# A change to a kernel

A Trainium2 kernel in raw Bass. Each change is traced through the code before it is run; then its result is given, and at the end why.

## The inputs

From the reference program:

~~~python
D_MODEL = 1024
BATCH = 1
SEQ = 256
DEPTH = 1
DEC_BATCH = 1
DEC_SEQ = 1024
PAST_LEN = 128
MIX_WIDTH = D_MODEL
ATTN_WIDTH = MIX_WIDTH // 2
FOURIER_WIDTH = MIX_WIDTH - ATTN_WIDTH
N_ATTN_HEADS = 4
ATTN_HEAD_V = ATTN_WIDTH // N_ATTN_HEADS
ATTN_HEAD_QK = ATTN_HEAD_V // 2
N_FOURIER_GROUPS = 4
FOURIER_GROUP = FOURIER_WIDTH // N_FOURIER_GROUPS
IN_PROJ_WIDTH = 3 * ATTN_WIDTH + FOURIER_WIDTH
Q_BLOCK = 128
PEER_HEADS = 8
PEER_N_KEYS = 128
PEER_N_EXPERTS = PEER_N_KEYS * PEER_N_KEYS
PEER_QUERY_DIM = 128
PEER_HALF = PEER_QUERY_DIM // 2
PEER_TOPK = 16
TOKEN_BLOCK = 128
LN_EPS = 1e-5
RMS_EPS = 1e-5
DEEPNORM_ALPHA = (2 * DEPTH) ** 0.25
DEEPNORM_BETA = (8 * DEPTH) ** -0.25
kernel_name = 'hybrid_diffattn_fnet_peer_encoder'
_drawn_inputs = setup_inputs
def setup_inputs(seed: int = 0) -> dict:
    key = jax.random.key(seed)
    ks = jax.random.split(key, 24)
    f32 = jnp.float32
    def nrm(k, shape, scale):
        return jax.random.normal(k, shape, f32) * scale
    col_scale = jnp.concatenate([jnp.ones((2 * ATTN_WIDTH,), f32),
                                 jnp.full((ATTN_WIDTH + FOURIER_WIDTH,), DEEPNORM_BETA, f32)])
    return {
        'x_prompt': nrm(ks[0], (BATCH, SEQ, D_MODEL), 1.0),
        'x_sample': nrm(ks[1], (DEC_BATCH, DEC_SEQ, D_MODEL), 1.0),
        'ln_in_g': 1.0 + nrm(ks[2], (D_MODEL,), 0.02),
        'ln_in_b': nrm(ks[3], (D_MODEL,), 0.02),
        'w_in': nrm(ks[4], (DEPTH, D_MODEL, IN_PROJ_WIDTH), D_MODEL ** -0.5) * col_scale,
        'lambda_q1': nrm(ks[5], (DEPTH, ATTN_HEAD_QK), 0.1),
        'lambda_k1': nrm(ks[6], (DEPTH, ATTN_HEAD_QK), 0.1),
        'lambda_q2': nrm(ks[7], (DEPTH, ATTN_HEAD_QK), 0.1),
        'lambda_k2': nrm(ks[8], (DEPTH, ATTN_HEAD_QK), 0.1),
        'subln_g': 1.0 + nrm(ks[9], (DEPTH, ATTN_HEAD_V), 0.02),
        'w_fourier': nrm(ks[10], (DEPTH, N_FOURIER_GROUPS, FOURIER_GROUP, FOURIER_GROUP),
                         FOURIER_GROUP ** -0.5 * DEEPNORM_BETA),
        'b_fourier': nrm(ks[11], (DEPTH, N_FOURIER_GROUPS, FOURIER_GROUP), 0.02),
        'w_out': nrm(ks[12], (DEPTH, MIX_WIDTH, D_MODEL), MIX_WIDTH ** -0.5 * DEEPNORM_BETA),
        'ln1_g': 1.0 + nrm(ks[13], (DEPTH, D_MODEL), 0.02),
        'ln1_b': nrm(ks[14], (DEPTH, D_MODEL), 0.02),
        'peer_wq': nrm(ks[15], (DEPTH, D_MODEL, PEER_HEADS * PEER_QUERY_DIM), D_MODEL ** -0.5),
        'peer_subkeys': nrm(ks[16], (DEPTH, PEER_HEADS, 2, PEER_N_KEYS, PEER_HALF), PEER_HALF ** -0.5),
        'peer_u': nrm(ks[17], (DEPTH, PEER_N_EXPERTS, D_MODEL), D_MODEL ** -0.5),
        'peer_v': nrm(ks[18], (DEPTH, PEER_N_EXPERTS, D_MODEL), DEEPNORM_BETA),
        'ln2_g': 1.0 + nrm(ks[19], (DEPTH, D_MODEL), 0.02),
        'ln2_b': nrm(ks[20], (DEPTH, D_MODEL), 0.02),
    }
def setup_inputs(seed=0):
    import zlib
    import numpy as np
    out = dict(_drawn_inputs(seed))
    spreads = {}
    factors = {}
    for name, (base, spread) in spreads.items():
        noise = np.random.default_rng([zlib.crc32(name.encode()), seed]).standard_normal(out[name].shape)
        drawn = base * np.exp(spread * noise) if base else spread * noise
        out[name] = __import__('jax').numpy.asarray(drawn.astype(out[name].dtype))
    for name, factor in factors.items():
        out[name] = (out[name] * factor).astype(out[name].dtype)
    return out
~~~

## The kernel

This version passes the check below. Parts that the changes do not touch are left out, as marked.

~~~python
from collections import namedtuple
from contextlib import ExitStack
import numpy as np
import concourse.bass as bass
from concourse import mybir
F32 = mybir.dt.float32
U32 = mybir.dt.uint32
F32R = mybir.dt.float32r
BF16 = mybir.dt.bfloat16
ALU = mybir.AluOpType
ACT = mybir.ActivationFunctionType
AX = mybir.AxisListType
P = 128
D = 1024
DC = D // P
S_PROMPT, S_SAMPLE = 256, 1024
NT = (S_PROMPT + S_SAMPLE) // P
T = NT * P
H = 4
HF = 4
DQK = 64
PH = 8
NK = 128
TOPK = 16
NSLOT = PH * TOPK
EPS = 1e-5
ALPHA = 2.0 ** 0.25
LAMBDA_INIT = 0.8 - 0.6
OUT_SCALE = 1.0 - LAMBDA_INIT
SLOPES = [2.0 ** (-8.0 * (h + 1) / H) for h in range(H)]
BATCHES = [(0, S_PROMPT // P), (S_PROMPT // P, S_SAMPLE // P)]
NT_P = S_PROMPT // P
DIST_W = 2 * S_SAMPLE - P
RING = 8
NG_P, NG_S = 2, 3
NG = NG_P + NG_S
RING_P = 8
KEPT = 4
FILL_BEFORE, FILL_UNIT, FILL_HALF = 216, 2, 4
FILL_BESIDE = 28
ACTS_AT_UNIT = 20
FILL_TRUNK = FILL_BEFORE + FILL_UNIT * (32 - 2)
assert FILL_BEFORE + ACTS_AT_UNIT * FILL_UNIT == NG_P * 128
ND = NT - NG
TD = ND * P
HN = TD // 2
ROUND = 4
NR = NK // ROUND
U_SLOTS = 3
NH = 2
HELD = range(NG - NH, NG)
HALF_AT = [0, 6, 12, 17, 22, 27, 32]
PIECES, GATES_A, GATES_B = 35, 25, 34
PIECES_AT = [7] * 5 + [0] + [6] * 5 + [5]
HELD_AT = [0, 6]
RING_1 = 5
PHASE_2 = (NH - 1) * 2 * NSLOT
assert NR == HALF_AT[-1] and sum(PIECES_AT) == NH * PIECES and len(PIECES_AT) <= NR
GB_T = 4
NB = P // GB_T
SCORES_AT, LOAD_AT, EXP_AT = 16, 18, 26
ROWS = [(2, 3)] * (NT - NG - 1) + [(1, 4)]
assert RING == RING_P and 2 * HN == TD and 2 * NSLOT % RING_P == 0
WIDE_A, NARROW_B = 4, 4
NCAND = WIDE_A * TOPK + (TOPK - WIDE_A) * NARROW_B
assert all(a < WIDE_A or b < NARROW_B for a in range(TOPK) for b in range(TOPK) if (a + 1) * (b + 1) <= TOPK)
NEG = -3.0e38
DVE_ORDER = ("p 1 1 1 1 1 1 g0 1 l0 1 1 1 u3 g1 v0 l1 1 1 v1 g2 v2 l2 v3 u4 1 1 g3 1 l3 1 u5 1 1 u6 1 1 "
             "a0 a1 1 1 a2 1 1 1 a3 *")
Scratch = namedtuple("Scratch", "scur cand pick vals idf pabf iab eidf posu pshift pquot iu which")
def token_blocks():
    return [(a, min(a + 512, T)) for a in range(0, T, 512)]
QUERY_BLOCKS = [(a, a + 2) for a in range(0, NT, 2)]
def build(nc, x, ln_g, ln_b, w_in, lq1, lk1, lq2, lk2, subln_g, w_f, b_f, w_out, ln1_g, ln1_b,
          wq, skt, pu, ut, pv, ln2_g, ln2_b, dft_sample, dft_prompt, dft_chan, gates, kept, held, out):
    ctx = ExitStack()
    with ctx:
        origin = (nc.sbuf_base + 31) // 32 * 32
        def sb(name, at, cols, dt=F32):
            assert origin + 4 * (at + cols) <= nc.sbuf_usable_end
            return nc.alloc_sbuf_tensor_at(name, [P, cols], dt, offset=origin + 4 * at)
        def sem(name):
            return ctx.enter_context(nc.semaphore(name))
        BIG, XLN, QK, WB, GB, SM = 0, 20480, 30720, 40960, 49152, 51200
        big = sb("big", BIG, NT * 2 * D)
        xln = sb("xln", XLN, NT * D)
        qk = sb("qk", QK, DC * T)
        wbuf = sb("wbuf", WB, 8 * D)
        gb = sb("gb", GB, 2 * D)
        ident = sb("ident", SM, P)
        idx_sb = sb("idx_sb", SM + P, NG * P, U32)
        small = sb("small", SM + (NG + 1) * P, 1240)
        ah_sb, al_sb = sb("ah_sb", BIG, 4 * TD, F32R), sb("al_sb", BIG + 4 * TD, 4 * TD, F32R)
        peer_sb = sb("peer_sb", BIG + 8 * TD, 2 * D)
        x_at = BIG + 8 * D
        assert 8 * TD + 2 * D <= 8 * D
        xh_sb, xl_sb = sb("xh_sb", x_at, DC * TD, F32R), sb("xl_sb", x_at + DC * TD, DC * TD, F32R)
        assert x_at >= BIG + 8 * D and x_at + 2 * DC * TD <= XLN
        vh_sb, vl_sb = sb("vh_sb", QK, 4 * D, F32R), sb("vl_sb", QK + 4 * D, 4 * D, F32R)
        v_raw = sb("v_raw", QK + 4 * D, 4 * D)
        u_at = (WB, QK + 8 * D, BIG + 18 * D)
        uh_sb = [sb(f"uh_sb{k}", a, D, F32R) for k, a in enumerate(u_at)]
        ul_sb = [sb(f"ul_sb{k}", a + D, D, F32R) for k, a in enumerate(u_at)]
        u_raw = [sb(f"u_raw{k}", a + D, D) for k, a in enumerate(u_at)]
        gate_sb = sb("gate_sb", WB + 2 * D, 3 * TD)
        late_sb = sb("late_sb", WB + 2 * D + 3 * TD, 5 * D)
        look_at = WB + 2 * D + 3 * TD + 2 * D
        look_sb = sb("look_sb", look_at, GB + 2 * D - NG_S * NSLOT - look_at)
        assert x_at + 2 * DC * TD <= BIG + 18 * D
        vf = big[:, DC * T:].rearrange("p (t n) -> p t n", t=NT)
        xn = xln[:, :].rearrange("p (t n) -> p t n", t=NT)
        xtb = [big[:, 0:2 * D].rearrange("p (c t) -> p c t", c=DC), big[:, 2 * D:10 * D].rearrange("p (c t) -> p c t", c=DC)]
        qkb = [qk[:, 0:2 * D].rearrange("p (c t) -> p c t", c=DC), qk[:, 2 * D:10 * D].rearrange("p (c t) -> p c t", c=DC)]
        w_vf_p = big[:, 12 * D:20 * D].rearrange("p (m c n) -> p m c n", m=2, c=DC)
        w_out_p = big[:, 2 * D:10 * D].rearrange("p (c n) -> p c n", c=DC)
        wq_p = big[:, 12 * D:20 * D].rearrange("p (m c n) -> p m c n", m=8, c=DC)
        w8 = wbuf[:, :].rearrange("p (m c n) -> p m c n", m=8, c=DC)
        w2 = wbuf[:, :].rearrange("p (m c n) -> p m c n", m=2, c=DC)
# ... lines 119 to 121 left out
        def early(cols):
            a = early_at[0]
            early_at[0] += cols
            assert early_at[0] <= 10 * D
            return qk[:, a:a + cols]
        def consts(flat):
            return (flat[:, 0:P], flat[:, P:2 * P], flat[:, 2 * P:2 * P + HF * P].rearrange("p (g e) -> p g e", g=HF),
                    flat[:, 6 * P:6 * P + HF])
        four_c = [consts(early(6 * P + 8)), consts(gb)]
        trigb = [gb[:, :].rearrange("p (k g s) -> p k g s", k=2, g=HF),
                 big[:, 2 * D:6 * D].rearrange("p (k g s) -> p k g s", k=2, g=HF)]
        ztb = [early(2 * S_PROMPT).rearrange("p (b s) -> p b s", b=2), gb[:, D:2 * D].rearrange("p (b s) -> p b s", b=2)]
        dft_p = early(4 * S_PROMPT).rearrange("p (k c s) -> p k c s", k=2, c=2)
# ... lines 135 to 147 left out
        def sm(cols):
            a = n_small[0]
            n_small[0] += cols
            assert n_small[0] <= 1240
            return small[:, a:a + cols]
# ... lines 153 to 174 left out
        def wk(cols):
            a = at[0]
            at[0] += cols
            assert at[0] <= 8 * D
            return big[:, 12 * D + a:12 * D + a + cols]
        late_at = [0]
        def lk(cols):
            a = late_at[0]
            late_at[0] += cols
            assert look_at + late_at[0] <= GB + 2 * D - NG_S * NSLOT
            return look_sb[:, a:a + cols]
# ... lines 186 to 203 left out
        iab = pre.iab
        hot = big[:, 10 * D:12 * D].rearrange("p (w b n) -> p w b n", w=2, b=8)
        slot_t = wk(3 * P).rearrange("p (w t) -> p w t", w=3)
        xq = wk(3 * NSLOT).bitcast(BF16).rearrange("p (q c s) -> p q c s", q=3, c=2)
        sq = pre.pquot[:, 0:2, :]
        stack = wk(4 * NSLOT).bitcast(BF16).rearrange("p (r c s) -> p r c s", r=4, c=2)
        ident_h = wk(P // 2).bitcast(BF16)
        tab = big[:, 8 * D:10 * D].bitcast(BF16).rearrange("p (g k n) -> p g k n", g=8, k=4)
        hot_flat = hot.rearrange("p w b n -> p (w b n)")
        val, digit1, digit0 = (hot_flat[:, k * NK:(k + 1) * NK] for k in range(3))
        pick32 = hot_flat[:, 3 * NK:3 * NK + 32]
        idx = idx_sb[:, 0:NG * P].rearrange("p (t s) -> p t s", t=NG)
        fixed_p = [big[:, 0:D], big[:, D:2 * D], qk[:, 0:D], qk[:, D:2 * D]]
        ring_trunk = fixed_p + [xn[:, NT - KEPT + k, :] for k in range(KEPT)]
        ring_late = fixed_p + [big[:, (16 + k) * D:(17 + k) * D] for k in range(KEPT)]
        assert len(ring_trunk) == len(ring_late) == RING_P
        def row_p(n):
            return (ring_trunk if n < FILL_TRUNK else ring_late)[n % RING_P]
        act_p, coef_p, gact_p, gates_p = (big[:, 10 * D + 2 * k * NSLOT:10 * D + 2 * (k + 1) * NSLOT]
                                          .rearrange("p (t s) -> p t s", t=NG_P) for k in range(4))
        sum_p = big[:, 11 * D:12 * D]
        spread = [wbuf[:, :].rearrange("p (j t) -> p j t", j=NK), big[:, 0:8 * D].rearrange("p (j t) -> p j t", j=NK)]
        xh = xh_sb[:, :].rearrange("p (c t) -> p c t", c=DC)
        xl = xl_sb[:, :].rearrange("p (c t) -> p c t", c=DC)
        ah = ah_sb[:, :].rearrange("p (e t) -> p e t", e=ROUND)
        al = al_sb[:, :].rearrange("p (e t) -> p e t", e=ROUND)
        uh = [u[:, :].rearrange("p (c i) -> p c i", c=DC) for u in uh_sb]
        ul = [u[:, :].rearrange("p (c i) -> p c i", c=DC) for u in ul_sb]
        vh = vh_sb[:, :].rearrange("p (e d) -> p e d", e=ROUND)
        vl = vl_sb[:, :].rearrange("p (e d) -> p e d", e=ROUND)
        vr = v_raw[:, :].rearrange("p (e d) -> p e d", e=ROUND)
        g_in_two = [gate_sb[:, 0:TD], big[:, 8 * TD + 2 * D:9 * TD + 2 * D]]
        hid = [gate_sb[:, TD:2 * TD], gate_sb[:, 2 * TD:3 * TD]]
        act, coef, gact = (big[:, 9 * TD + 2 * D + k * NSLOT:9 * TD + 2 * D + (k + 1) * NSLOT] for k in range(3))
        assert 9 * TD + 2 * D + 3 * NSLOT <= 8 * D
        ring = [peer_sb[:, 0:D], xn[:, 0, :], xn[:, 1, :]] + [late_sb[:, k * D:(k + 1) * D] for k in range(5)]
        assert len(ring) == RING
        xcur = peer_sb[:, D:2 * D]
        gates_g = gb[:, 2 * D - NG_S * NSLOT:2 * D].rearrange("p (t s) -> p t s", t=NG_S)
        staged = [big[:, (2 + 2 * k) * D:(4 + 2 * k) * D] for k in range(NH)]
        gains_p = (big[:, 8 * D:9 * D], big[:, 9 * D:10 * D])
        gains_s = (wbuf[:, 0:D], wbuf[:, D:2 * D])
        twin = [ctx.enter_context(nc.psum_tensor(f"twin{b}", [P, 1024], F32)) for b in range(4)]
        wide = twin[2:]
        acc = [twin[2], twin[3], twin[0], twin[1], twin[2]]
        assert len(acc) == ND
        act_psum = [t[:, :].rearrange("p (h n) -> p h n", h=2) for t in twin[:2]]
        def bank(n):
            return twin[n // 2][:, 512 * (n % 2):512 * (n % 2) + 512]
        def score_bank(t, c):
            return bank(4 * t + c if t < NT_P else (6 if t <= NG + 1 else 2) + c % 2)
        x_in = [sem(f"x_in{t}") for t in range(NT)]
        gain_in = [sem(f"gain_in{k}") for k in range(3)]
        block_in = [sem(f"block_in{m}") for m in range(8)]
        w_vf_in = [sem(f"w_vf_in{m}") for m in range(2)]
        dft_in = [sem(f"dft_in{k}") for k in range(2)]
        four_in = sem("four_in")
        lam_in = sem("lam_in")
        w_out_in = sem("w_out_in")
        sk_in = sem("sk_in")
        const_done = sem("const_done")
        dve_chain = sem("dve_chain")
        var_done = sem("var_done")
        std_done = sem("std_done")
        ln_in_done = sem("ln_in_done")
        xt_mm, xt_ev = sem("xt_mm"), sem("xt_ev")
        qk_mm, qk_ev = sem("qk_mm"), sem("qk_ev")
        vf_mm, vf_ev = sem("vf_mm"), sem("vf_ev")
        dft_mm, dft_ev = sem("dft_mm"), sem("dft_ev")
        z_mm, z_ev = sem("z_mm"), sem("z_ev")
        f_mm, f_ev = sem("f_mm"), sem("f_ev")
        lam_dots, lam_exp = sem("lam_dots"), sem("lam_exp")
        s_mm, biased, exped, diffed = sem("s_mm"), sem("biased"), sem("exped"), sem("diffed")
# ... lines 277 to 282 left out
        wq_mm, wq_ev = sem("wq_mm"), sem("wq_ev")
        sc_mm, sc_ev = sem("sc_mm"), sem("sc_ev")
        iota_done = sem("iota_done")
        sc_cur = sem("sc_cur")
# ... lines 287 to 298 left out
        v_in = [sem(f"v_in{e}") for e in range(ROUND)]
        held_out, held_in = sem("held_out"), sem("held_in")
        g_in = [sem(f"g_in{e}") for e in range(2)]
        uh_done, ul_done = sem("uh_done"), sem("ul_done")
# ... lines 303 to 323 left out
        def turn_of(t):
            return t if t < NG - NH else t - NH
        def items_of(q):
            h = max(k for k in range(2 * NG_S) if HALF_AT[k] <= q)
            mine = range(HALF_AT[h], HALF_AT[h + 1])
            pieces = [PIECES_AT[r] if r < len(PIECES_AT) else 0 for r in range(NR)]
            total = NSLOT + sum(pieces[r] for r in mine)
            ends = [total * (r + 1 - mine[0]) // len(mine) - sum(pieces[mine[0]:r + 1]) for r in mine]
            first = ends[q - mine[0] - 1] if q > mine[0] else 0
            slots = [("slot", h * NSLOT + n) for n in range(first, ends[q - mine[0]])]
            looks = [("look", sum(pieces[:q]) + n) for n in range(pieces[q])]
            if q < HALF_AT[1] and HELD[0] == NT_P:
                return looks + slots
            both = sorted([((k + 0.5) / len(x), x[k]) for x in (slots, looks) for k in range(len(x))])
            return [what for _, what in both]
        def round_of(piece):
            return next(r for r in range(NR) if sum(PIECES_AT[:r + 1]) > piece)
        @block.sync
        def _(sp):
# ... lines 343 to 345 left out
            def load_consts(b):
                cc, scn, wf, bf = four_c[b]
                sp.dma_start(cc, dft_chan[0]).then_inc(four_in, 16)
                sp.dma_start(scn, dft_chan[1]).then_inc(four_in, 16)
                sp.dma_start(wf, w_f.rearrange("g c e -> c g e")).then_inc(four_in, 16)
                sp.dma_start(bf, b_f.rearrange("g e -> e g"), allow_slow_non_contiguous=True).then_inc(four_in, 16)
            def load_gains(k, g, b):
                sp.dma_start(g_row, g.partition_broadcast(P)).then_inc(gain_in[k], 16)
                sp.dma_start(b_row, b.partition_broadcast(P)).then_inc(gain_in[k], 16)
# ... lines 355 to 364 left out
            for k in range(2):
                sp.dma_start(dft_p[:, k], dft_prompt[k].rearrange("(c p) s -> p c s", p=P)).then_inc(dft_in[k], 16)
            for a, v in enumerate((lq1, lk1, lq2, lk2)):
                sp.dma_start(lam4[:, a, :], v.partition_broadcast(P)).then_inc(lam_in, 16)
            sp.dma_start(sub_g, subln_g.partition_broadcast(P)).then_inc(lam_in, 16)
# ... lines 370 to 377 left out
            load_gains(1, ln1_g, ln1_b)
            sp.wait_ge(xt_ev, 2 * NT)
            for k in range(KEPT):
                sp.dma_start(kept[k * P:(k + 1) * P, :], xn[:, NT - KEPT + k, :]).then_inc(kept_out, 16)
            for m in range(2):
                sp.wait_ge(qk_mm, 8 + 8 * (m + 1))
                sp.dma_start(w2[:, m], w_in_v[:, :, D + 512 * m:D + 512 * (m + 1)]).then_inc(w_vf_in[m], 16)
            sp.wait_ge(x1_done, NT_P)
            load_consts(1)
            for n in (1, 2):
                for k in range(2):
                    if n == 1:
                        sp.wait_ge(vf_mm, 2 * NT_P + (NT - NT_P) * (k + 1))
                    else:
                        sp.wait_ge(dft_mm, 2 * HF * (n - 1) + HF * (k + 1))
                    sp.dma_start(w2[:, k], dft_sample[k].rearrange("(c p) s -> p c s", p=P)[
                        :, :, 512 * (n - 1):512 * n]).then_inc(dft_in[k], 16)
            sp.wait_ge(f_mm, 3 * HF)
            sp.wait_ge(f_ev, 3 * HF)
            load_gains(1, ln1_g, ln1_b)
            sp.wait_ge(pv_mm, NT * H)
            sp.wait_ge(diffed, NT * H)
            sp.dma_start(wfull, w_out_v).then_inc(w_out_in, 16)
            for k in range(RING_P - KEPT, RING_P):
                sp.wait_ge(row_used_p[k], len(range(k, FILL_TRUNK, RING_P)))
            sp.wait_ge(kept_out, 16 * KEPT)
            for k in range(KEPT):
                sp.dma_start(xn[:, NT - KEPT + k, :], kept[k * P:(k + 1) * P, :]).then_inc(x_in[NT - KEPT + k], 16)
            sp.wait_ge(wo_mm, 2 * NT)
            for m in range(8):
                sp.dma_start(w8[:, m], wq_v[:, :, m * P:(m + 1) * P]).then_inc(block_in[m], 16)
            sp.wait_ge(x1_done, NT)
            sp.dma_start(skb[1], skt.rearrange("c d h n -> (c d) h n")).then_inc(sk_in, 16)
            sp.wait_ge(wq_mm, 8 * len(QUERY_BLOCKS))
            for rows, v in zip(gains_p, (ln2_g, ln2_b)):
                sp.dma_start(rows, v.partition_broadcast(P)).then_inc(gain_in[2], 16)
            for k, t in enumerate(HELD):
                sp.wait_ge(sc_ev, 4 * t + 4)
                sp.dma_start(held[k], staged[k]).then_inc(held_out, 16)
            for t in range(NT_P):
                sp.wait_ge(y_done, t + 1)
                sp.dma_start(out[t * P:(t + 1) * P, :], xn[:, t, :]).then_inc(y_out, 16)
            g_by_i = gates.rearrange("j i t -> i j t")
            for m in range(2):
                sp.sem_inc(g_out[m], 16)
            def store_gates(i, m):
                sp.wait_ge(g_ev, i * NB + (NB // 2 * (m + 1) + 4))
                sp.dma_start(g_by_i[:, :, bass.ds(i * P + 64 * m, 64)], spread[m]).then_inc(g_out[m], 16)
            with sp.Fori(0, ND - 1) as i:
                for m in range(2):
                    store_gates(i, m)
            store_gates(ND - 1, 0)
            v_by_j = pv.rearrange("(i j) d -> j i d", j=NK)
            def load_u(c):
                if c >= U_SLOTS:
                    sp.wait_ge(h_mm, c - U_SLOTS + 1)
                sp.dma_start(u_raw[c % U_SLOTS][:, :], ut[c]).then_inc(u_in[c % U_SLOTS], 16)
            def load_gates(c):
                if c >= 2:
                    sp.wait_ge(gated, c - 1)
                sp.dma_start(g_in_two[c % 2], gates[c]).then_inc(g_in[c % 2], 16)
            def load_v(q, e):
                if q:
                    sp.wait_ge(y_mm, q * ND)
                sp.dma_start(vr[:, e, :], v_by_j[q * ROUND + e]).then_inc(v_in[e], 16)
            def load_held(k):
                if k:
                    sp.wait_ge(retrieved, NT - NH + k)
                sp.dma_start(look.scur.rearrange("p r n -> p (r n)"), held[k]).then_inc(held_in, 16)
            sp.wait_ge(g_out[0], 16 * (ND + 1))
            load_u(0)
            sp.wait_ge(sc_ev, 4 * NT)
            load_u(1)
            sp.wait_ge(held_out, 16 * NH)
            load_held(0)
            for e in range(ROUND):
# ... lines 454 to 460 left out
            for q in range(NR):
                for e in range(ROUND):
                    if q:
                        load_v(q, e)
                for n in range(1, NH):
                    if q == HELD_AT[n]:
                        load_held(n)
                for k in range(ROUND):
# ... lines 469 to 480 left out
        def _(pool):
# ... lines 482 to 485 left out
            def distances_of(b):
                pool.iota(distb[b], pattern=[[-1, dist_w[b]]], base=BATCHES[b][1] * P - P, channel_multiplier=1,
                          allow_small_or_imprecise_dtypes=True).then_inc(iota_done, 1)
            def options(which):
                pool.iota(which, pattern=[[1, TOPK], [0, PH]], base=0, channel_multiplier=0,
                          allow_small_or_imprecise_dtypes=True).then_inc(iota_done, 1)
# ... lines 492 to 496 left out
            for n in range(2 * NG_P * NSLOT):
                v, t, c = n // (NG_P * NSLOT), n // NSLOT % NG_P, n % NSLOT
                if n == FILL_BEFORE:
                    pool.wait_ge(dft_mm, 3 * 2 * HF)
                    distances_of(1)
                if v == 0 and c == 0:
                    pool.wait_ge(retrieved, t + 1)
                    pool.sem_inc(slots_free, 1)
                if n == 2:
                    pool.wait_ge(sc_ev, 4 * NT_P)
                    pool.sem_inc(slots_free, 1)
                if n == RING_P - KEPT:
# ... lines 509 to 527 left out
            def then(ins):
                made[0] += 1
                ins.then_inc(tab_step, 1)
                pool.wait_ge(tab_step, made[0])
# ... lines 532 to 554 left out
            def hot_tile(i, rows):
                pool.wait_ge(turn_ev, i + 1)
                for b in range(NB):
                    pool.wait_ge(g_mm, i * NB + b + 1)
                    pool.sem_inc(slots_free, 1)
                    for k in range(rows):
                        t = GB_T * b + k
                        last = pool.tensor_scalar(hot[:, 0, 4 * (b % 2) + k, :], iota_row, slot_t[:, 0, t:t + 1],
                                                  slot_t[:, 2, t:t + 1], ALU.is_equal, ALU.mult)
                    last.then_inc(hot_g, 1)
# ... lines 565 to 568 left out
            for m in range(2):
                pool.wait_ge(g_out[m], 16 * (ND + 1))
            pool.wait_ge(sc_ev, 4 * NT)
            options(look.which)
            pool.wait_ge(y_out, 16 * NT_P)
            for n in range(2 * NG_S * NSLOT):
                g, v, c = n // (2 * NSLOT), n // NSLOT % 2, n % NSLOT
                k, before = turns[n]
                if v == 0 and c == 0:
                    pool.wait_ge(retrieved, NT - NG_S + g + 1)
                    pool.sem_inc(slots_free, 1)
                if n == PHASE_2 + RING_1:
                    pool.wait_ge(retrieved, NT)
                    pool.sem_inc(slots_free, 1)
                pool.wait_ge(row_used[k], before)
                pool.sem_inc(slots_free, 1)
                pool.indirect_dma_start(ring[k], None, (pu, pv)[v],
                                        bass.IndirectOffsetOnAxis(ap=idx[:, NG_P + g, c:c + 1], axis=0))\
                    .then_inc(row_in[k], 16)
        units = [(h, b, qt) for b, (_, nt) in enumerate(BATCHES) for h in range(H) for qt in range(nt)]
        def att_groups(u, k):
            return sum((BATCHES[b][1] + 3) // 4 for _, b, _ in units[:u]) + k // 4
        @block.scalar
        def _(act_e):
            def evac(dst, src, func=ACT.Copy, **kw):
                return nc.scalar.activation(dst, src, func, **kw)
            def take_std(which, t0, t1):
                act_e.wait_ge(var_done, which + 1)
                nc.scalar.activation(std[:, t0:t1], veps[:, t0:t1], ACT.Sqrt).then_inc(std_done, 1)
            def take_xt(b):
                t0, nt = BATCHES[b]
                for n in range(2 * t0, 2 * (t0 + nt)):
                    t, half = divmod(n, 2)
                    act_e.wait_ge(xt_mm, n + 1)
                    evac(xtb[b][:, 4 * half:4 * half + 4, (t - t0) * P:(t - t0 + 1) * P],
                         bank(n % 8).rearrange("p (c t) -> p c t", c=4)).then_inc(xt_ev, 1)
            def take_qk(b, m, a, w, n):
                act_e.wait_ge(qk_mm, n + 1)
                evac(qkb[b][:, m, a:a + w], bank(n % 4)[:, 0:w], scale=DQK ** -0.5 if m < 4 else 1.0)\
                    .then_inc(qk_ev, 1)
            def take_vf(b):
                t0, nt = BATCHES[b]
                n = 2 * t0
                for m in range(2):
                    for t in range(t0, t0 + nt):
                        act_e.wait_ge(vf_mm, n + 1)
                        evac(vf[:, t, 512 * m:512 * m + 512], bank(n % 8)).then_inc(vf_ev, 1)
                        n += 1
# ... lines 617 to 635 left out
            def take_output(v):
                act_e.wait_ge(pv_mm, v + 1)
                h, b, qt = units[v]
                tq = BATCHES[b][0] + qt
                o, n = bank(2 + v % 2)[:, 0:P], tq * H + h
                nc.scalar.activation(scratch, o, ACT.Square, scale=rinv[:, v % 2, 0:1],
                                     accum_out=ssq[:, n:n + 1]).then_inc(o_ev, 1)
                evac(vf[:, tq, 512 + h * P:512 + (h + 1) * P], o, scale=rinv[:, v % 2, 0:1]).then_inc(o_ev, 1)
            def attend(of):
                mine = [u for u, (_, b, _) in enumerate(units) if b == of]
                for u in mine:
                    nt = BATCHES[of][1]
# ... lines 648 to 665 left out
            def take_ot(b):
                t0, nt = BATCHES[b]
                act_e.wait_ge(ssq_done, b + 1)
                cols = slice(t0 * H, (t0 + nt) * H)
                nc.scalar.activation(rms[:, cols], ssq[:, cols], ACT.Sqrt).then_inc(rms_done, 1)
                for t in range(t0, t0 + nt):
                    act_e.wait_ge(ot_mm, t + 1)
                    evac(xtb[b][:, 0:4, (t - t0) * P:(t - t0 + 1) * P], bank(t % 8).rearrange("p (c t) -> p c t", c=4))\
                        .then_inc(ot_ev, 1)
            def take_queries(k):
                t0, t1 = QUERY_BLOCKS[k]
                b = int(k > 0)
                a = t0 - BATCHES[b][0]
                for h in range(2 * t0, 2 * t1):
                    t, half = divmod(h, 2)
                    act_e.wait_ge(x1t_mm, h + 1)
                    evac(xtb[b][:, 4 * half:4 * half + 4, (t - t0 + a) * P:(t - t0 + a + 1) * P],
                         bank(h % 4).rearrange("p (c t) -> p c t", c=4)).then_inc(x1t_ev, 1)
                for m in range(8):
                    n = 8 * k + m
                    act_e.wait_ge(wq_mm, n + 1)
                    evac(qkb[b][:, m, a * P:(a + t1 - t0) * P], bank(4 + n % 2)[:, 0:(t1 - t0) * P])\
                        .then_inc(wq_ev, 1)
            def load_scores(t, turn):
                if t:
                    act_e.wait_ge(sc_used, turn)
                for c in range(4):
                    act_e.wait_ge(sc_mm, 4 * t + c + 1)
                    last = evac(pre.scur.rearrange("p r n -> p (r n)")[:, 512 * c:512 * c + 512], score_bank(t, c))
                    last.then_inc(sc_ev, 1)
                act_e.wait_ge(sc_ev, 4 * t + 4)
                act_e.sem_inc(sc_cur, 1)
            def hold_scores(t):
                for c in range(4):
                    act_e.wait_ge(sc_mm, 4 * t + c + 1)
                    evac(staged[t - HELD[0]][:, 512 * c:512 * c + 512], score_bank(t, c)).then_inc(sc_ev, 1)
            def gate_exps(turn):
                act_e.wait_ge(best_sub, turn + 1)
                flat = best.rearrange("p h k -> p (h k)")
                nc.scalar.activation(flat, flat, ACT.Exp).then_inc(gate_exp, 1)
            take_std(0, 0, NT_P)
            take_xt(0)
            for m in range(8):
                take_qk(0, m, 0, S_PROMPT, m)
            take_std(1, NT_P, NT)
            take_vf(0)
            act_e.wait_ge(lam_dots, 1)
            nc.scalar.activation(elam, lam2, ACT.Exp).then_inc(lam_exp, 1)
            take_fourier(0, [0])
            attend(0)
            take_ot(0)
            take_std(2, 0, NT_P)
            act_e.wait_ge(wo_mm, 2 * NT_P)
            take_xt(1)
            take_queries(0)
            load_scores(0, 0)
            for n in range(8, 24):
                m, a = divmod(n - 8, 2)
                take_qk(1, m, 512 * a, 512, n)
                if n == 8 + 3:
                    load_scores(1, 1)
                if n == 8 + 5:
                    gate_exps(0)
            gate_exps(1)
            act_e.wait_ge(retrieved, NT_P)
            take_vf(1)
            take_fourier(1, [1, 2])
            attend(1)
            take_ot(1)
            take_std(3, NT_P, NT)
            act_e.wait_ge(wo_mm, 2 * NT)
            for k in range(1, len(QUERY_BLOCKS)):
                take_queries(k)
                if k == 1 and HELD[0] > NT_P:
                    load_scores(NT_P, NT_P)
            for t in HELD:
                hold_scores(t)
            take_std(4, 0, NT_P)
            before = [*range(NT_P, NG - NH), NG, NG + 1]
            if before[0] == NG:
                load_scores(NG, NG - NH)
            for t, following in zip(before, before[1:]):
                load_scores(following, turn_of(following))
                gate_exps(turn_of(t))
            act_e.wait_ge(held_out, 16 * NH)
            act_e.wait_ge(y_done, NT_P)
            def hot_j_rows(i, b):
                act_e.wait_ge(dist_mm, i * NB + b + 1)
                act_e.wait_ge(g_mm, i * NB + b + 1)
                nc.scalar.activation(hot[:, 1, 4 * (b % 2):4 * (b % 2) + GB_T, :].rearrange("p k n -> p (k n)"),
                                     bank(4 + b % 2), ACT.Relu, bias=iota_row[:, 1:2], scale=-1.0).then_inc(hot_j, 1)
            def hot_i_rows(i, b):
                at = ROWS[i][1]
                if at == GB_T:
                    return
                for k in range(at, GB_T):
                    t = GB_T * b + k
                    c = (k - at) * NK
                    last = nc.scalar.activation(hot[:, 0, 4 * (b % 2) + k, :], bank(b % 2)[:, c:c + NK], ACT.Relu,
                                                bias=slot_t[:, 2, t:t + 1], scale=slot_t[:, 1, t:t + 1])
                last.then_inc(hot_i, 1)
            def store_bank(i, b):
                if b % (NB // 2) == 0:
                    act_e.wait_ge(g_out[b // (NB // 2)], i * 16 + 16)
                act_e.wait_ge(g_mm, i * NB + b + 3)
                t0 = GB_T * (b % (NB // 2))
                evac(spread[b // (NB // 2)][:, :, t0:t0 + GB_T],
                     bank(6 + b % 2).rearrange("p (t j) -> p j t", t=GB_T)).then_inc(g_ev, 1)
            def spread_tile(i, left):
                act_e.wait_ge(turn_mm, i + 1)
                act_e.wait_ge(g_mm, i * NB + 2)
                evac(stack[0:96, :, :, :].rearrange("p r c s -> p (r c s)"), twin[1][0:96, :])
                evac(slot_t[:, 0, :], bank(0)[:, 0:P])
                evac(slot_t[:, 1, :], bank(0)[:, P:2 * P], scale=-1.0)
                evac(slot_t[:, 2, :], bank(0)[:, P:2 * P]).then_inc(turn_ev, 1)
                act_e.wait_ge(turn_ev, i + 1)
                for b in range(NB + 2):
                    if left > 1 and b == LOAD_AT:
                        load_scores(i + (NG + 2), i + (NG + 2 - NH))
                    if left > 0 and b == EXP_AT:
                        gate_exps(i + (NG + 1 - NH))
                    if b < NB:
                        hot_j_rows(i, b)
# ... lines 789 to 801 left out
            def u_hi(c):
                act_e.wait_ge(u_in[c % U_SLOTS], 16 * (c // U_SLOTS + 1))
                evac(uh_sb[c % U_SLOTS][:, :], u_raw[c % U_SLOTS][:, :]).then_inc(uh_done, 1)
            def v_hi(q, e):
                act_e.wait_ge(v_in[e], 16 * (q + 1))
                evac(vh[:, e, :], vr[:, e, :]).then_inc(vh_done, 1)
            def load_x(g):
                evac(xcur, xn[:, NG_P + g, :]).then_inc(x_cur, 1)
            def peer_round(q):
                def gelu(e):
                    c = q * ROUND + e
                    act_e.wait_ge(h_mm, c + 1)
                    if c >= 2:
                        act_e.wait_ge(al_done, c - 1)
                    evac(hid[c % 2].rearrange("p (h t) -> p h t", h=2),
                         act_psum[c % 2][:, :, 0:HN], ACT.Gelu_apprx_tanh).then_inc(hid_done, 1)
                def gated_hi(e):
                    c = q * ROUND + e
                    act_e.wait_ge(gated, c + 1)
                    if q and e == 0:
                        act_e.wait_ge(y_mm, q * ND)
                    evac(ah[:, e, :], hid[c % 2]).then_inc(ah_done, 1)
                def next_u(k):
                    if q * ROUND + k < NK:
                        u_hi(q * ROUND + k)
# ... lines 827 to 841 left out
                next_u(6)
                for k in range(NH):
                    if q == round_of(k * PIECES + GATES_A):
                        gate_exps(NT - NH + k)
                for g in range(NG_S):
                    if q == HALF_AT[2 * g + 1] - 1:
                        act_e.wait_ge(acts, g + 1)
                        evac(gact, act, ACT.Gelu_apprx_tanh).then_inc(gacts, 1)
                    if g and q == HALF_AT[2 * g] - 1:
                        act_e.wait_ge(merged, g)
                        load_x(g)
# ... lines 853 to 864 left out
        def _(pe):
# ... lines 866 to 880 left out
            def project_qk(b, m, a, w, n):
                if n >= 4:
                    pe.wait_ge(qk_ev, n - 3)
                for c in range(DC):
                    last = nc.tensor.matmul(bank(n % 4)[:, 0:w], w8[:, m, c, :], xtb[b][:, c, a:a + w],
                                            start=(c == 0), stop=(c == DC - 1))
                last.then_inc(qk_mm, 1)
# ... lines 888 to 932 left out
            def att_scores(u, first):
                h, b, qt = units[u]
                w_all = BATCHES[b][1] * P
                for c in range(2):
                    if not first:
                        pe.wait_ge(biased, 2 * (u - 1) + c + 1)
                    rows = slice(c * DQK, (c + 1) * DQK)
                    for k in range(0, w_all, 512):
                        w = min(512, w_all - k)
                        last = nc.tensor.matmul(wide[c][:, k:k + w], qkb[b][rows, h, qt * P:(qt + 1) * P],
                                                qkb[b][rows, 4 + h, k:k + w], start=True, stop=True)
                    last.then_inc(s_mm, 1)
            def mix_values(u):
# ... lines 946 to 955 left out
                for j in range(nt):
                    if j % 4 == 0:
                        pe.wait_ge(at_ev, att_groups(u, j) + 1)
                    if u >= 2 and j == 0:
                        pe.wait_ge(o_ev, 2 * (u - 1))
                    last = nc.tensor.matmul(bank(2 + u % 2)[:, 0:P], difftb[b][:, j, :],
                                            vf[:, t0 + j, h * P:(h + 1) * P], start=(j == 0), stop=(j == nt - 1))
                last.then_inc(pv_mm, 1)
            def attend(of):
                mine = [u for u, (_, b, _) in enumerate(units) if b == of]
                att_scores(mine[0], True)
                for u in mine:
                    if u < mine[-1]:
                        att_scores(u + 1, False)
                    mix_values(u)
# ... lines 971 to 992 left out
            def scores_of(t):
                b = int(t >= NT_P)
                a = t - BATCHES[b][0]
                for n in range(4):
                    c, h4 = divmod(n, 2)
                    if b:
                        pe.wait_ge(sc_ev, 4 * t + n - 1)
                    rows = slice(c * DQK, (c + 1) * DQK)
                    for j in range(4):
# ... lines 1002 to 1045 left out
            for t in range(NT_P):
                scores_of(t)
            pe.wait_ge(sc_ev, 4)
            for n in range(8, 24):
                m, a = divmod(n - 8, 2)
                project_qk(1, m, 512 * a, 512, n)
            pe.wait_ge(qk_ev, 24)
            pe.wait_ge(sc_ev, 4 * NT_P)
            project_vf(1, w2)
            fourier(1, [1, 2], w2)
# ... lines 1056 to 1063 left out
            for t in range(NT_P + 1, NG + 2):
                scores_of(t)
            pe.wait_ge(sc_ev, 4 * (NG + 2))
            pe.sem_inc(g_mm, 2)
            pe.wait_ge(tab_done, 32)
            def distances(i, b):
                r, g = divmod(b, 8)
                at = ROWS[i][1]
                last = nc.tensor.matmul(bank(4 + b % 2), stack[:, r, 1, :], tab[:, g, :, :].rearrange("p k n -> p (k n)"),
                                        start=True, stop=True)
                if at < GB_T:
                    last = nc.tensor.matmul(bank(b % 2)[:, 0:(GB_T - at) * NK], stack[:, r, 0, :],
                                            tab[:, g, at:GB_T, :].rearrange("p k n -> p (k n)"), start=True, stop=True)
                last.then_inc(dist_mm, 1)
            for i in range(ND):
                pe.wait_ge(retrieved, i + (NG - NH + 1))
                if i:
                    pe.wait_ge(sc_ev, 4 * min(i + NG + 2, NT))
                for w, m in enumerate((iab[:, 0, :], gate)):
                    nc.tensor.transpose(bank(0)[:, w * P:(w + 1) * P], m, ident[:, :])
# ... lines 1084 to 1136 left out
                def part(t, e):
                    toks = slice(t * P, (t + 1) * P)
                    for n, (lhs, rhs) in enumerate(((ah, vh), (ah, vl), (al, vh))):
                        for h in range(2):
                            last = nc.tensor.matmul(
                                acc[t][:, 512 * h:512 * h + 512], lhs[:, e, toks],
                                rhs[:, e, 512 * h:512 * h + 512], start=(e == 0 and n == 0),
                                stop=(e == ROUND - 1 and n == 2))
                    return last
                def ready(e):
                    pe.wait_ge(ah_done, q * ROUND + (e + 1))
                    pe.wait_ge(al_done, q * ROUND + (e + 1))
                    pe.wait_ge(vh_done, q * ROUND + (e + 1))
                    pe.wait_ge(vl_done, q * ROUND + (e + 1))
# ... lines 1151 to 1167 left out
            def peer_round(q, j):
                for e in range(ROUND):
                    activations(q, j, e)
                sums(q)
# ... lines 1172 to 1177 left out
        def _(dve):
            done = [0]
            def link(ins):
                done[0] += 1
                ins.then_inc(dve_chain, 1)
                dve.wait_ge(dve_chain, done[0])
            def ln_stats(t):
                for j in range(2):
                    link(nc.vector.bn_stats(stats[:, t, 6 * j:6 * j + 6], xn[:, t, 512 * j:512 * j + 512]))
                link(nc.vector.bn_aggr(mv[:, t, :], stats[:, t, :]))
            def ln_apply(which, t0, t1, ready, k, gains, rows=(g_row, b_row)):
                nc.vector.tensor_scalar(veps[:, t0:t1], mv[:, t0:t1, 1], EPS, None, ALU.add).then_inc(var_done, 1)
                dve.wait_ge(std_done, which + 1)
                link(nc.vector.reciprocal(rstd[:, t0:t1], std[:, t0:t1]))
                dve.wait_ge(gain_in[k], gains)
                for t in range(t0, t1):
                    r = xn[:, t, :]
                    link(nc.vector.scalar_tensor_tensor(out=r, in0=r, scalar=mv[:, t, 0:1], in1=rows[0],
                                                        op0=ALU.subtract, op1=ALU.mult))
                    nc.vector.scalar_tensor_tensor(out=r, in0=r, scalar=rstd[:, t:t + 1], in1=rows[1],
                                                   op0=ALU.mult, op1=ALU.add).then_inc(ready, 1)
            def norm_in(which, t0, t1):
                for t in range(t0, t1):
                    dve.wait_ge(x_in[t], 16)
                    ln_stats(t)
                ln_apply(which, t0, t1, ln_in_done, 0, 32)
# ... lines 1204 to 1286 left out
            def prompt_acts():
                for m in range(NG_P * NSLOT - RING_P, NG_P * NSLOT):
                    dve.wait_ge(row_used_p[m % RING_P], m // RING_P + 1)
                dve.sem_inc(acts_p, 1)
            def prompt_coefs():
                dve.wait_ge(gacts_p, 1)
                nc.vector.tensor_tensor(coef_p, gact_p, gates_p, ALU.mult).then_inc(coefs_p, 1)
                for t in range(NG_P):
                    nc.vector.tensor_scalar(xn[:, t, :], xn[:, t, :], ALPHA, None, ALU.mult).then_inc(coefs_p, 1)
                dve.wait_ge(coefs_p, 1 + NG_P)
            def fill_unit(u):
                if u == ACTS_AT_UNIT:
                    prompt_acts()
                elif u == ACTS_AT_UNIT + 1:
                    prompt_coefs()
                else:
                    fill(FILL_UNIT)
# ... lines 1304 to 1316 left out
            def step(ins):
                steps[0] += 1
                ins.then_inc(chain, 1)
                dve.wait_ge(chain, steps[0])
            def behind(ins):
                steps[0] += 1
                ins.then_inc(chain, 1)
                if steps[0] > 1:
                    dve.wait_ge(chain, steps[0] - 1)
            def restart():
                dve.wait_ge(chain, steps[0])
                dve.sem_clear(chain)
                steps[0] = 0
            def u_lo(c):
                k = c % U_SLOTS
                dve.wait_ge(uh_done, c + 1)
                nc.vector.tensor_tensor(ul_sb[k][:, :], u_raw[k][:, :], uh_sb[k][:, :].bitcast(F32), ALU.subtract)\
                    .then_inc(ul_done, 1)
            def v_lo(q, e):
                dve.wait_ge(vh_done, q * ROUND + e + 1)
                nc.vector.tensor_tensor(vl[:, e, :], vr[:, e, :], vh[:, e, :].bitcast(F32), ALU.subtract)\
                    .then_inc(vl_done, 1)
            def retrieval(turn, w, tile, options):
                def begin():
                    if w is look:
                        dve.wait_ge(held_in, 16 * (turn - (NT - NH) + 1))
                    else:
                        dve.wait_ge(sc_cur, turn + 1)
                    dve.sem_inc(scores_seen, 1)
                def top8(k, two):
                    if steps[0]:
                        dve.wait_ge(chain, steps[0])
                    for v, _, row in two:
                        behind(nc.vector.max(v[:, 8 * k:8 * k + 8], row))
                    for v, i, row in two:
                        behind(nc.vector.max_index(i[:, 8 * k:8 * k + 8], v[:, 8 * k:8 * k + 8], row))
                    if k == 0:
                        for v, _, row in two:
                            behind(nc.vector.match_replace(row, v[:, 0:8], row, NEG))
                def rows(r, k):
                    if r == 0 and k == 0:
                        begin()
                    top8(k, [(w.vals[:, n, :], w.iu[:, n, :], w.scur[:, n, :]) for n in (r, r + 1)])
# ... lines 1360 to 1372 left out
                def heads(h, k):
                    top8(k, [(best[:, n, :], w.posu[:, n, :], w.cand[:, n, :]) for n in (h, h + 1)])
# ... lines 1375 to 1429 left out
                def gates_a():
                    step(nc.vector.tensor_copy(mx8, best[:, :, 0]))
                    nc.vector.tensor_tensor(best, best, mx8.unsqueeze(2).broadcast_to([P, PH, TOPK]),
                                            ALU.subtract).then_inc(best_sub, 1)
                def gates_b():
                    dve.wait_ge(gate_exp, turn + 1)
                    step(nc.vector.tensor_reduce(gsum, best, AX.X, ALU.add))
                    step(nc.vector.reciprocal(gsum, gsum))
                    if tile is None:
                        dst = gate
                    else:
                        dst = gates_p[:, tile, :] if tile < NG_P else gates_g[:, tile - NG_P, :]
                    nc.vector.tensor_tensor(dst.rearrange("p (k h) -> p h k", k=TOPK), best,
                                            gsum.unsqueeze(2).broadcast_to([P, PH, TOPK]), ALU.mult)\
                        .then_inc(retrieved, 1)
# ... lines 1445 to 1469 left out
            def hot_rows(i, b, rows):
                dve.wait_ge(g_mm, i * NB + b + 1)
                for k in range(*rows):
                    t = GB_T * b + k
                    last = nc.vector.tensor_scalar(hot[:, 0, 4 * (b % 2) + k, :], iota_row, slot_t[:, 0, t:t + 1],
                                                   slot_t[:, 2, t:t + 1], ALU.is_equal, ALU.mult)
                last.then_inc(hot_v, 1)
# ... lines 1477 to 1501 left out
            def slot_done(n):
                k, before = turns[n]
                dve.wait_ge(row_used[k], before + 1)
            def slot(n):
                (k, before), g, v, c = turns[n], n // (2 * NSLOT), n // NSLOT % 2, n % NSLOT
                y = xn[:, NG_P + g, :]
                dve.wait_ge(row_in[k], 16 * (before + 1))
                if v == 0:
                    nc.vector.tensor_tensor_reduce(ring[k], ring[k], xcur, 1.0, 0.0, ALU.mult, ALU.add,
# ... lines 1511 to 1521 left out
            def merge(g):
                for n in (2 * NSLOT * (g + 1) - 2, 2 * NSLOT * (g + 1) - 1):
                    slot_done(n)
                y = xn[:, NG_P + g, :]
                nc.vector.tensor_tensor(y, y, xcur, ALU.add).then_inc(merged, 1)
            def coefficients(g):
                for n in range(2 * NSLOT * g + NSLOT - RING, 2 * NSLOT * g + NSLOT):
                    slot_done(n)
                dve.sem_inc(acts, 1)
                dve.wait_ge(gacts, g + 1)
                nc.vector.tensor_tensor(coef, gact, gates_g[:, g, :], ALU.mult).then_inc(coefs, 1)
                nc.vector.tensor_scalar(xn[:, NG_P + g, :], xcur, ALPHA, None, ALU.mult).then_inc(coefs, 1)
                dve.wait_ge(coefs, g * 2 + 2)
            def gated_part(c):
                dve.wait_ge(hid_done, c + 3)
                dve.wait_ge(g_in[c % 2], 16 * (c // 2 + 1))
                nc.vector.tensor_tensor(hid[c % 2], hid[c % 2], g_in_two[c % 2], ALU.mult).then_inc(gated, 1)
            def lo_part(c):
                dve.wait_ge(ah_done, c + 1)
                e = c % ROUND
                nc.vector.tensor_tensor(al[:, e, :], hid[c % 2], ah[:, e, :].bitcast(F32), ALU.subtract)\
                    .then_inc(al_done, 1)
            def add(q, t):
                dve.wait_ge(y_mm, q * ND + t + 1)
                dve.wait_ge(y_add, q * ND + t + 1)
                nc.vector.tensor_tensor(xn[:, NG + t, :], xn[:, NG + t, :], acc[t][:, :], ALU.add).then_inc(y_add, 1)
            looks = []
            for k, t in enumerate(HELD):
                looks += retrieval(NT - NH + k, look, t, 6)
            assert len(looks) == NH * PIECES
            def item(what, n):
                if what == "slot":
                    slot(n)
                else:
                    looks[n]()
                    if n % PIECES == PIECES - 1:
                        restart()
# ... lines 1559 to 1598 left out
def dft_tables(n, scale):
    a = 2.0 * np.pi * ((np.arange(n)[:, None] * np.arange(n)[None, :]) % n) / n
    return np.cos(a) * scale, np.sin(a) * scale
def kernel(**inputs):
# ... lines 1603 to 1623 left out
    for name, a in arrays.items():
        feed[f"in_{name}"] = _np.ascontiguousarray(a)
        args.append(nc.dram_tensor(f"in_{name}", a.shape, F32, kind="ExternalInput").ap())
    args.append(nc.dram_tensor("spread_gates", (NK, P, TD), F32, kind="Internal").ap())
    args.append(nc.dram_tensor("kept_rows", (KEPT * P, D), F32, kind="Internal").ap())
    args.append(nc.dram_tensor("held_scores", (NH, P, 2 * PH * NK), F32, kind="Internal").ap())
    args.append(nc.dram_tensor("out_y", (T, D), F32, kind="ExternalOutput").ap())
# ... lines 1631 to 1635 left out
~~~

## The check

Each version is built for the chip and then run in the instruction-level simulator with its race detector on. The run must end, and the outputs must be finite and agree with the reference within bounds. A version can fail by a data race, a semaphore race, a deadlock, NaN or inf, wrong values, a read of memory that it has not written, or a refusal by the build. The simulator fills memory that was never written with NaN and refuses most reads of bytes that still belong to an earlier tile. The race detector takes semaphore waits and drains, with what follows from them, as order. Queue order serves between TensorE's matmuls and transposes, except in the row-tile case below; on another engine it does not order a compute instruction's write after an earlier compute instruction's read, whatever the distance. It also counts as data races, when nothing orders them, two engines on one PSUM bank and 32-partition quadrant, reads included; two matmuls from different row tiles of one tiling mode into one bank and quadrant; and two Pool instructions in which different Q7 cores both read or both write the same 16 partitions, the cores being counted from each operand's start partition. A wait on an engine's compute instruction covers its earlier compute instructions. Most reads of SBUF or PSUM bytes last written under another tensor's name are refused, padding included.

## Change 1, to the kernel above

~~~diff
--- before.py
+++ after.py
@@ -47,12 +47,12 @@
 ROUND = 4
 NR = NK // ROUND
 U_SLOTS = 3
-NH = 2
+NH = 3
 HELD = range(NG - NH, NG)
 HALF_AT = [0, 6, 12, 17, 22, 27, 32]
 PIECES, GATES_A, GATES_B = 35, 25, 34
-PIECES_AT = [7] * 5 + [0] + [6] * 5 + [5]
-HELD_AT = [0, 6]
+PIECES_AT = [27, 8] + [0] * 5 + [7] * 5 + [0, 5] + [4] * 7 + [2]
+HELD_AT = [0, 6, 12]
 RING_1 = 5
 PHASE_2 = (NH - 1) * 2 * NSLOT
 assert NR == HALF_AT[-1] and sum(PIECES_AT) == NH * PIECES and len(PIECES_AT) <= NR
@@ -240,7 +240,7 @@
         assert len(ring) == RING
         xcur = peer_sb[:, D:2 * D]
         gates_g = gb[:, 2 * D - NG_S * NSLOT:2 * D].rearrange("p (t s) -> p t s", t=NG_S)
-        staged = [big[:, (2 + 2 * k) * D:(4 + 2 * k) * D] for k in range(NH)]
+        staged = [big[:, a * D:(a + 2) * D] for a in (12, 2, 4)]
         gains_p = (big[:, 8 * D:9 * D], big[:, 9 * D:10 * D])
         gains_s = (wbuf[:, 0:D], wbuf[:, D:2 * D])
         twin = [ctx.enter_context(nc.psum_tensor(f"twin{b}", [P, 1024], F32)) for b in range(4)]
@@ -408,10 +408,12 @@
                 sp.dma_start(w8[:, m], wq_v[:, :, m * P:(m + 1) * P]).then_inc(block_in[m], 16)
             sp.wait_ge(x1_done, NT)
             sp.dma_start(skb[1], skt.rearrange("c d h n -> (c d) h n")).then_inc(sk_in, 16)
+            sp.wait_ge(sc_ev, 4 * HELD[0] + 4)
+            sp.dma_start(held[0], staged[0]).then_inc(held_out, 16)
             sp.wait_ge(wq_mm, 8 * len(QUERY_BLOCKS))
             for rows, v in zip(gains_p, (ln2_g, ln2_b)):
                 sp.dma_start(rows, v.partition_broadcast(P)).then_inc(gain_in[2], 16)
-            for k, t in enumerate(HELD):
+            for k, t in [*enumerate(HELD)][1:]:
                 sp.wait_ge(sc_ev, 4 * t + 4)
                 sp.dma_start(held[k], staged[k]).then_inc(held_out, 16)
             for t in range(NT_P):
@@ -736,14 +738,14 @@
             act_e.wait_ge(wo_mm, 2 * NT)
             for k in range(1, len(QUERY_BLOCKS)):
                 take_queries(k)
-                if k == 1 and HELD[0] > NT_P:
-                    load_scores(NT_P, NT_P)
-            for t in HELD:
+                if k == 1:
+                    hold_scores(NT_P)
+            for t in HELD[1:]:
                 hold_scores(t)
             take_std(4, 0, NT_P)
             before = [*range(NT_P, NG - NH), NG, NG + 1]
-            if before[0] == NG:
-                load_scores(NG, NG - NH)
+            act_e.wait_ge(held_out, 16 * NH)
+            load_scores(NG, NG - NH)
             for t, following in zip(before, before[1:]):
                 load_scores(following, turn_of(following))
                 gate_exps(turn_of(t))
~~~

### Trace

**1. The diff, hunk by hunk.**
- Constants: `NH` 2→3, so `HELD = range(2,5)` and `NT - NH` = 7. New `PIECES_AT` and `HELD_AT`. `PHASE_2` goes from 256 to 512. DRAM `held_scores` gets a third block.
- `staged`: big[12D:14D], big[2D:4D], big[4D:6D] for tiles 2, 3, 4.
- SP: the store of `held[0]` moves ahead of the `wq_mm` wait and the gains, behind `sc_ev` ≥ 12. The later loop stores k = 1, 2.
- ACT: at k == 1 `hold_scores(2)` replaces `load_scores(2, 2)`. Tiles 3 and 4 are held later. A wait `held_out` ≥ 48 goes in front of `load_scores(NG, NG - NH)`.

**2. Counts.** `PIECES_AT` sums 27+8 = 35, 5·7 = 35, 5+28+2 = 35, giving 105 = 3·35. Its length is 2+5+5+2+7+1 = 22 ≤ 32. Both asserts hold, and `len(looks)` is NH·PIECES.

**3. Turn numbers.** The retrieval order is tiles 0, 1 (turns 0, 1), tiles 5..9 (turns 2..6), tiles 2, 3, 4 (turns 7, 8, 9). ACT: `load_scores(5, 2)`. `before` = [5, 6], so one trip gives `load_scores(6, 3)` and `gate_exps(2)`. In the spread loop at i = 0, `load_scores(7, 4)` and `gate_exps(3)` serve tiles 7 and 6; i = 2 loads tile 9 as turn 6. The exps run 2, 3, ... without a gap. PE waits `retrieved` ≥ i+3, which is tile 5+i at turn 2+i. All agree.

**4. Score banks and `sc_ev`.** Does PE still get its banks back? `score_bank(2, c)` is bank 6 + c%2. `scores_of` waits `sc_ev` ≥ 8+n-1 before product n. `hold_scores(2)` waits `sc_mm` 9..12 and increments `sc_ev` once per part, at the same point of the ACT stream as the removed load. `sc_ev` goes 8→12, then 16 and 20 for tiles 3 and 4, then 24 and 28, which meets PE's `4 * (NG + 2)`. The PE lines around tile 2's products are left out, but `range(NT_P + 1, NG + 2)` shows that tile 2 comes before them.

**5. Removed wait `sc_used` ≥ 2.** big[12D:14D] lies in the `wk` area, possibly on `pre.scur` (its definition is left out). Can DVE still be reading turn 1's scratch? ACT executed `act_e.wait_ge(retrieved, NT_P)` before `take_vf(1)`, so both prompt retrievals had ended.

**6. Other owners of 12D..14D.** `vf` tiles 2 and 3 sit there. ACT waits `wo_mm` ≥ 2·NT before `take_queries(1)`, so the output projection is finished. `wq_p` covers 12D..20D but belongs to the first query block, whose products ACT evacuated long before. The last `KEPT` places of `ring_late` start at 16D, `act_p` and `sum_p` lie in 10D..12D, and `xtb[1]` ends at 10D. No printed writer remains. Keeping tile 2 at 2D would have hit `xtb[1]`, still read by blocks 2..4; at 12D it does not.

**7. The store against the next load.** `load_scores(5, 2)` may overwrite staged[0]. It comes after `held_out` ≥ 48, the full count of all three DMAs. The Trainium skill's DMA page says only the full 16 per DMA means landed; 48 can be met only by all three in full. SP reads staged[0] after `sc_ev` ≥ 12, which covers ACT's four evacuations. Closed by the moved wait.

**8. Does the moved wait make a cycle?** For 48, SP needs `sc_ev` 12, `wq_mm` 40, `sc_ev` 16 and 20. All come from ACT and PE work earlier than the wait. The inserted `sc_ev` ≥ 12 on SP follows `block_in` and `sk_in`, the loads that PE needs for tile 2's scores; the gains behind it are for the later norm. No cycle there.

**9. Does `take_std(4, ...)` block DVE's turn 2?** Turn 2 formerly got its scores at k == 1; now `sc_cur` reaches 3 only after `take_std(4)`, which needs DVE's `var_done` = 5. If DVE's stream began turn 2 before the prompt's last norm, both would stand still. `FILL_BESIDE` hints that fills run beside a retrieval. The deciding DVE lines are left out. The old ACT code had a branch `if before[0] == NG`, placed after `take_std(4)`, and `items_of` tests `HELD[0] == NT_P`, so this configuration is provided for in the printed parts. It remains an open risk, not a finding.

**10. Tiles 3 and 4 staging.** Index t - HELD[0] = 1, 2 gives 2D and 4D. ACT has passed `wq_mm` 40, so the PE reads of `xtb[1]` are over.

**11. Look and slot schedule.** Half 0 has total 163; ends are 27-27 = 0, 54-35 = 19, 46, 73, 100, 128. Round 0 has 27 looks and no slot; round 1 has 8 looks, then 19 slots, by `return looks + slots`. Pool's first gather needs `retrieved` ≥ 8, met by piece 34 in round 1 before slot 0. Half 1 ends are 27, 47, 67, 87, 107, 128. Half 2, total 145: 29, 53, 78, 103, 128. Half 3, total 146: 25, 50, 75, 100, 128. All rise.

**12. Later tiles.** Piece 69 falls in round 11; slot 256, needing `retrieved` 9, in round 12. Piece 104 falls in round 21; slot 512, needing 10, in round 22. Ring places 5..7 overlap `look_sb`; Pool waits `retrieved` ≥ 10 at n = 517, and `PHASE_2` = 512 keeps five places until then. The formation of `turns` is left out.

**13. Held reloads.** `load_held(1)` at q = 6 waits `retrieved` 8 (round 1) and is read from round 7. `load_held(2)` at q = 12 waits 9 (round 11) and is read from round 13. DVE waits `held_in` 16, 32, 48. Each overwrite of `look.scur` follows the finished retrieval.

**14. Exps.** Pieces 25, 60, 95 fall in rounds 0, 10, 19; `gates_b` in rounds 1, 11, 21. An exp thus never has to precede its use within one round. In round 0 piece 25 is nearly last, and ACT waits for it after `next_u(6)`. The rest of both rounds is left out; no printed line makes DVE need an ACT step behind that exp.

**15. Gates of tile 2.** `gates_b` writes `gates_g[:, 0, :]` in round 1. `coefficients(0)` at round 6 comes after slots whose rows Pool fetched behind `retrieved` ≥ 8, so the read is ordered.

**16. Weighing.** No fault was found in the printed lines. The riskiest new access is ACT's `load_scores(5, 2)` over the bytes SP stores from 12D, closed by `act_e.wait_ge(held_out, 16 * NH)`. The remaining doubt is a deadlock around DVE's turn 2 and `take_std(4)`. The forecast is that the version passes.

Verdict before the run: it passes the check (chance of passing: 75 in 100).

### Result

The version passed the check. It also gave the right result on a Trainium2 chip.

## Why change 1 passed

A near version failed with a semaphore race:

~~~text
SemaphoreRace: Activation (I-8774) waits for semaphore $202 held_out >= 16, which can be met by SP (I-179) (incremented it to 16) and also by SP (I-186) (incremented it to 48): on hardware the wait may pass after either.
~~~

From that version to this one:

~~~diff
--- before.py
+++ after.py
@@ -745,5 +745,5 @@
             take_std(4, 0, NT_P)
             before = [*range(NT_P, NG - NH), NG, NG + 1]
-            act_e.wait_ge(held_out, 16)
+            act_e.wait_ge(held_out, 16 * NH)
             load_scores(NG, NG - NH)
             for t, following in zip(before, before[1:]):
~~~

The easiest place to break is tile 5's scores entering the shared scratch. Tile 2 is staged at big[12D:14D], the start of the `wk` area, likely `pre.scur` itself; its allocation is left out. SP's store of `held[0]` reads those bytes, and ACT's `load_scores(NG, NG - NH)` may overwrite them. All three stores increment one semaphore, `held_out`.

`act_e.wait_ge(held_out, 16 * NH)` stands directly before the load and asks for 48, the sum of three increments of 16. No subset of the stores reaches it, so staged[0] has been read in full.

The near version waited there for 16. The simulator's message says SP (I-179), which brought the count to 16, and SP (I-186), which brought it to 48, can both meet that wait. I-179 is likely the `held[0]` store and I-186 likely the last one. The Trainium skill's DMA page gives the chip's reason: engines finish independently, so DMAs in flight on one semaphore can fill a count between them before the first has landed.

The wait closes no cycle. SP's stores need `sc_ev` 12, `wq_mm` 40, `sc_ev` 16 and 20, all supplied by work ahead of it.

The trace in hindsight. The forecast was right, and step 7 decided it: 48 needs all three stores in full, which is what separates this version from the near one. One wording there is false. "Closed by the moved wait": the wait before the load is an added one, and the `act_e.wait_ge(held_out, 16 * NH)` after the exps still stands. The recounted sums, slot ends and turns hold.

Steps 5 and 6 rested on the left-out `wk` allocations and query projection, step 9 on left-out DVE lines, steps 12 and 14 on the unseen `turns` and parts of the rounds. The result settles step 9's doubt, a deadlock between turn 2 and `take_std(4, 0, NT_P)`: the run ended. It also shows that the extra held tile's schedule completes.

To carry over. When a buffer is reused after one of several DMA stores that share a semaphore, check that the wait counts every increment that is ordered neither after the wait nor after the increments it counts, not just the first store's 16.
